# A change to a kernel

A Trainium2 kernel in Tile. Each change is traced through the code before it is run; then its result is given, and at the end why.

## The inputs

From the reference program:

~~~python
D_MODEL = 1024
BATCH = 1
SEQ = 2048
DEPTH = 1
DEC_BATCH = 8
DEC_SEQ = 8
PAST_LEN = 2048
PAGE_SIZE = 128
ATTN_WIDTH = D_MODEL // 2
POOL_WIDTH = D_MODEL - ATTN_WIDTH
HEAD_DIM = 64
N_HEADS = ATTN_WIDTH // HEAD_DIM
N_KV_HEADS = 2
GROUP = N_HEADS // N_KV_HEADS
WINDOW = 128
BLOCK = 128
ROPE_THETA = 10000.0
POOL_WINDOWS = (2, 4, 8, 16)
N_POOL_GROUPS = len(POOL_WINDOWS)
POOL_CG = POOL_WIDTH // N_POOL_GROUPS
POOL_BUF = max(POOL_WINDOWS) - 1
D_FF = 4 * D_MODEL
PLE_DIM = 256
EPS = 1e-6
Q_COLS = N_HEADS * HEAD_DIM
KV_COLS = N_KV_HEADS * HEAD_DIM
IN_COLS = Q_COLS + 2 * KV_COLS + POOL_WIDTH
NEG = -1e30
kernel_name = "hymba_pool_swa_sink_decoder_step"
_drawn_inputs = setup_inputs
def setup_inputs(seed: int = 0) -> dict:
    key = jax.random.key(seed)
    ks = jax.random.split(key, 24)
    f32 = jnp.float32
    nrm = lambda k, s: jax.random.normal(k, s, f32)
    gain = lambda k, n: 1.0 + 0.1 * nrm(k, (DEPTH, n))
    return {
        "x_prompt": nrm(ks[0], (BATCH, SEQ, D_MODEL)),
        "x_sample": nrm(ks[1], (DEC_BATCH, DEC_SEQ, D_MODEL)),
        "state_k": nrm(ks[2], (DEPTH, DEC_BATCH, WINDOW, N_KV_HEADS, HEAD_DIM)),
        "state_v": nrm(ks[3], (DEPTH, DEC_BATCH, WINDOW, N_KV_HEADS, HEAD_DIM)),
        "state_pool": nrm(ks[4], (DEPTH, DEC_BATCH, POOL_BUF, POOL_WIDTH)),
        "p_prompt": nrm(ks[5], (DEPTH, BATCH, SEQ, PLE_DIM)),
        "p_sample": nrm(ks[6], (DEPTH, DEC_BATCH, DEC_SEQ, PLE_DIM)),
        "w_in": nrm(ks[7], (DEPTH, D_MODEL, IN_COLS)) * D_MODEL ** -0.5,
        "attn_sinks": 0.5 * nrm(ks[8], (DEPTH, N_HEADS)),
        "pool_w": nrm(ks[9], (DEPTH, N_POOL_GROUPS, POOL_CG, POOL_CG)) * POOL_CG ** -0.5,
        "pool_scale": gain(ks[10], POOL_WIDTH),
        "g_attn_out": gain(ks[11], ATTN_WIDTH),
        "g_pool_out": gain(ks[12], POOL_WIDTH),
        "w_out": nrm(ks[13], (DEPTH, ATTN_WIDTH + POOL_WIDTH, D_MODEL)) * (ATTN_WIDTH + POOL_WIDTH) ** -0.5,
        "g_pre_mix": gain(ks[14], D_MODEL),
        "g_post_mix": gain(ks[15], D_MODEL),
        "g_pre_mlp": gain(ks[16], D_MODEL),
        "g_post_mlp": gain(ks[17], D_MODEL),
        "w_up": nrm(ks[18], (DEPTH, D_MODEL, D_FF)) * D_MODEL ** -0.5,
        "w_down": nrm(ks[19], (DEPTH, D_FF, D_MODEL)) * D_FF ** -0.5,
        "w_ple": nrm(ks[20], (DEPTH, PLE_DIM, D_MODEL)) * PLE_DIM ** -0.5,
        "w_ple_gate": nrm(ks[21], (DEPTH, D_MODEL, D_MODEL)) * D_MODEL ** -0.5,
        "b_ple_gate": 0.01 * nrm(ks[22], (DEPTH, D_MODEL)),
    }
def setup_inputs(seed=0):
    import zlib
    import numpy as np
    out = dict(_drawn_inputs(seed))
    spreads = {}
    factors = {'attn_sinks': 8.0, 'b_ple_gate': 57.55}
    for name, (base, spread) in spreads.items():
        noise = np.random.default_rng([zlib.crc32(name.encode()), seed]).standard_normal(out[name].shape)
        drawn = base * np.exp(spread * noise) if base else spread * noise
        out[name] = __import__('jax').numpy.asarray(drawn.astype(out[name].dtype))
    for name, factor in factors.items():
        out[name] = (out[name] * factor).astype(out[name].dtype)
    return out
~~~

## The kernel

This version passes the check below. Parts that the changes do not touch are left out, as marked.

~~~python
# ... lines 1 to 5 stand in the diff
from concourse import mybir
from concourse._compat import with_exitstack
F32 = mybir.dt.float32
F32R = mybir.dt.float32r
BF16 = mybir.dt.bfloat16
AF = mybir.ActivationFunctionType
ALU = mybir.AluOpType
PSUM = bass.MemoryType.PSUM
P = 128
D = 1024
SEQ = 2048
NDEC = 8
TDEC = 8
NS = NDEC * TDEC
PAST = 2048
WIN = 128
HD = 64
NH = 8
DFF = 4096
# ... lines 25 to 28 left out
NT = SEQ // P
# ... lines 30 to 33 left out
C_ICNT = C_SMASK + 2 * 192
C_HOT = C_ICNT + 64
C_COLS = C_HOT + 4
ORDER = "f f f f l f a f f p a f f f f f a f p f a f f l a a p"
ORDERW = "e a e f f l f f f f p a f f f e f a f f p a f f f f p a a l"
ORDER1 = "f a f f f l a f f f p f a f f f f f p l f a a a p"
# ... lines 40 to 45 stand in the diff
    c = np.zeros((P, C_COLS), np.float32)
    p = np.arange(P)[:, None]
    j = np.arange(256)[None, :]
    c[:, C_MASK : C_MASK + 256] = np.where((j > p) & (j <= p + P), 0.0, NEG)
    b4, t = p // 32, p % 8
    for q in range(2):
        o = C_SMASK + q * 192
        js = np.arange(P)[None, :]
        c[:, o : o + P] = np.where(js > t, 0.0, NEG)
        jn = np.arange(NS)[None, :]
        ok = (jn // TDEC == q * 4 + b4) & (jn % TDEC <= t)
        c[:, o + P : o + 192] = np.where(ok, 0.0, NEG)
    for g, w in enumerate(POOL_W):
# ... lines 59 to 70 left out
def trunk(ctx: ExitStack, tc: tile.TileContext, i: dict, o: dict):
    nc = tc.nc
    V, A, G, T, SY = nc.vector, nc.scalar, nc.gpsimd, nc.tensor, nc.sync
# ... lines 74 to 76 left out
    p_t = i["p_t"].rearrange("(k p) t -> p k t", p=P)
    w_in, w_out, w_up, w_down = (i[n][0] for n in ("w_in", "w_out", "w_up", "w_down"))
    w_ple, w_gate = i["w_ple"][0], i["w_ple_gate"][0]
    yp = o["y_prompt"][0]
    ys = o["y_sample"].rearrange("b t d -> (b t) d")
    def xrows(t):
        return xs if t < 0 else xp[t * P : (t + 1) * P]
    cp = ctx.enter_context(tc.tile_pool(name="cp", bufs=1))
    dp = ctx.enter_context(tc.tile_pool(name="dp", bufs=1, space=bass.MemoryType.DRAM))
    ident = cp.tile([P, P], F32, name="ident")
    G.memset(ident, 0.0)
    G.affine_select(out=ident, in_=ident, compare_op=ALU.not_equal, fill=1.0, base=0, pattern=[[-1, P]], channel_multiplier=1)
# ... lines 89 to 99 left out
    def queue(out, in_):
        tc.keep_in_program_order(SY.dma_start(out, in_))
    def lo_of(out, full, hi, eng=V):
        eng.tensor_tensor(out=out, in0=full, in1=hi.bitcast(F32), op=ALU.subtract)
    def mm3(ps, lhs, rhs, first, last):
        T.matmul(ps, lhs[0], rhs[0], start=first, stop=False)
        T.matmul(ps, lhs[0], rhs[1], start=False, stop=False)
        T.matmul(ps, lhs[1], rhs[0], start=False, stop=last)
    def rstd_of(pool, ss, n, dim, cols=1):
        r = pool.tile([P, cols], F32, tag="rst", bufs=6, name="rst")
        G.tensor_scalar(out=r[:n], in0=ss, scalar1=1.0 / dim, scalar2=EPS, op0=ALU.mult, op1=ALU.add)
        q = pool.tile([P, cols], F32, tag="rsq", bufs=6, name="rsq")
        G.tensor_tensor(out=q[:n], in0=r[:n], in1=mhalf[:n].to_broadcast([n, cols]) if cols > 1 else mhalf[:n], op=ALU.pow)
        return q
    def pool(stack, name, bufs=1, **k):
        return stack.enter_context(tc.tile_pool(name=name, bufs=bufs, reuse_waits="tile", **k))
    def halves(x):
        return x[:, 0:4], x[:, 4:8]
    class Ring:
        def __init__(self, stack, name, k, **how):
            self.name, self.n, self.stack, self.how = name, 0, stack, how
            self.slots = []
            self.more(k)
        def more(self, k, stack=None):
            for _ in range(k):
                self.slots.append(pool(stack or self.stack, f"{self.name}{len(self.slots)}", **self.how))
# ... lines 126 to 130 left out
        def tile(self, shape, dt, slot=None, **k):
            p = slot or self.slots[self.n % len(self.slots)]
            self.n += slot is None
            return p.tile(shape, dt, tag=self.name, bufs=1, name=self.name, **k)
# ... lines 135 to 138 left out
    def sumsq(few, src, n, junk):
        ss = few.tile([P, 1], F32, tag="ss", bufs=3, name="ss")
        A.activation(out=junk[:n], in_=src, func=AF.Square, accum_out=ss[:n])
        return rstd_of(few, ss[:n], n, D)
    def fold(into, ps, tag="y", bufs=2, rows=512):
        s = into.tile([P, 512], F32, tag=tag, bufs=bufs, name="fold", padded_shape=[P, rows])
        V.tensor_copy(s[:NS], ps[NS:])
        V.tensor_tensor(out=ps[:NS], in0=ps[:NS], in1=s[:NS], op=ALU.add)
    def mmt(t, ps, a, w, first, last, more=False):
# ... lines 148 to 150 left out
        both = (ps, a, w[0])
# ... lines 152 to 156 left out
    def split_into(dst, src, copy, eng=V):
        copy(out=dst[:, 0], in_=src)
        lo_of(dst[:, 1], src, dst[:, 0], eng)
    class Mixed:
        def __init__(self, stack):
            self.wo = [pool(stack, f"wo{k}") for k in range(8)]
            self.msp, self.mrp = pool(stack, "msp"), pool(stack, "mrp")
            self.early = pool(stack, "early")
            self.w, self.m, self.z = {}, {}, {}
# ... lines 166 to 179 left out
        def product(self, t, nh, bank, into=None):
# ... lines 181 to 183 left out
            pab = [bank.tile([P, 512], F32, tag="acc", name="pab") for _ in range(2)]
# ... lines 185 to 211 left out
    with ExitStack() as sa:
        sw = sa.enter_context(ExitStack())
        wp = sw.enter_context(tc.tile_pool(name="wp", bufs=1, reuse_waits="tile"))
        fp = sw.enter_context(tc.tile_pool(name="fp", bufs=2, reuse_waits="tile"))
        ca = sa.enter_context(tc.tile_pool(name="ca", bufs=1, side="right", reuse_waits="tile"))
        pa = sa.enter_context(tc.tile_pool(name="pa", bufs=2, side="right", reuse_waits="tile"))
        scp = sa.enter_context(tc.tile_pool(name="scp", bufs=2, space=PSUM))
        tr = sa.enter_context(tc.tile_pool(name="tr", bufs=2, space=PSUM))
# ... lines 220 to 223 left out
            ps = tr.tile([P, 4, P], F32, tag="tr", name="spin")
# ... lines 225 to 243 left out
        pw = ca.tile([P, 2, 4, P], F32R, name="pw")
        def load_w_in(k, part):
            c0, cw = (0, 768) if part == 0 else (768, 512)
            raw = over.pool.tile([P, cw], F32, tag="raw", bufs=9, name="raw", padded_shape=[P, 768])
# ... lines 248 to 253 left out
            raw, sc = (over.pool.tile([P, 512], F32, tag="raw", bufs=9, name="raw", padded_shape=[P, 768]) for _ in range(2))
# ... lines 255 to 270 left out
            xt = fp.tile([P, 8, P], F32, tag="xt", bufs=2, name="xt")
# ... lines 272 to 288 left out
            cs = fp.tile([P, 128], F32, tag="cs", bufs=2, name="cs")
            r0 = SEQ if t < 0 else t * P
            queue(cs[:n], i["rope"][r0 : r0 + n])
            junk = fp.tile([P, D], BF16, tag="junk", bufs=1, name="junk")
# ... lines 293 to 371 left out
                    ps = tr.tile([P, 4, P], F32R, tag="tr", name="trk")
# ... lines 373 to 383 left out
                        ps = tr.tile([P, 4, P], F32R, tag="tr", name="trq")
# ... lines 385 to 400 left out
                    d = dp.tile([NS, c], F32, name="fresh")
# ... lines 402 to 410 left out
                pr = over.pool.tile([P, 4, 256], F32, tag="pr", bufs=2, name="pr")
# ... lines 412 to 452 left out
            part = over.pool.tile([P, 4, P], F32, tag="part", bufs=1, name="part")
# ... lines 454 to 457 left out
                    ps = tr.tile([P, 4, P], F32, tag="tr", name="trp")
                    for hh in range(4):
                        T.transpose(ps[:, hh, :], pr[:, hh, kb * P : (kb + 1) * P], ident)
                    pt = over.pool.tile([P, 2, 4, P], F32R, tag="pt", bufs=3, name="pt")
# ... lines 462 to 487 left out
            ps = tr.tile([P, 4, P], F32, tag="tr", name="tru")
# ... lines 489 to 560 left out
            ps = tr.tile([P, 512], F32, tag="tr", name="trq")
# ... lines 562 to 616 left out
                pt = tr.tile([P, 2, 2, P], F32, tag="tr", name="trps")
# ... lines 618 to 634 left out
        over_s = tc.tile_pool(name="over_s", bufs=1, side="right", reuse_waits="tile")
# ... lines 636 to 679 left out
        last = iter(())
        for t in range(-1, NT):
# ... lines 682 to 690 left out
            if t < 0:
# ... lines 692 to 696 left out
                over.pool = sa.enter_context(tc.tile_pool(name="over_p", bufs=1, side="right", reuse_waits="tile"))
                run(f)
            else:
                e = split_w_out((t - 3) % 4, (t - 3) // 4) if 3 <= t < 11 else iter(())
                if t == NT - 1:
                    sw.close()
                    s2 = ctx.enter_context(ExitStack())
                    mixed = Mixed(s2)
                    bank = sw.enter_context(tc.tile_pool(name="first", bufs=2, space=PSUM, reuse_waits="tile"))
                    e = mixed.first(bank)
                order = {NT - 2: ORDER1, NT - 1: ORDER2}.get(t, ORDERW if 3 <= t < 11 else ORDER)
                weave(order, a=attention(t, kp, qT, mix, sq), p=p, f=f, l=last, e=e)
                last = finish(t, mix, sq)
        run(last)
        sw.close()
    with ExitStack() as sb:
        acc = pool(sb, "acc", 6, space=PSUM)
        trb = pool(sb, "trb", 2, space=PSUM)
        def pairs_of(tp):
            return (2 * tp, 2 * tp + 1) if tp >= 0 else (-1,)
        def wid(tp):
            return P if tp >= 0 else NS // 2
        def pieces(tp):
            at = tp * P if tp >= 0 else NT // 2 * P
            end, out = at + wid(tp), []
            c = at
            while c < end:
                n = min(end, (c // UP_N + 1) * UP_N) - c
                out.append((c // UP_N, c % UP_N, c - at, n))
                c += n
            return out
        N_BLOCKS = (SEQ + NS) // 2 // UP_N
        A11, A12, A22, S1, S2, S3, S4 = range(7)
        hfd = [dp.tile([P, 7, 4, UP_N], F32, name=f"hfd{b}") for b in range(N_BLOCKS)]
# ... lines 731 to 736 stand in the diff
            eng.tensor_tensor(out=s[:, 2], in0=a11, in1=a21, op=ALU.subtract)
            eng.tensor_tensor(out=s[:, 3], in0=a12, in1=s[:, 1], op=ALU.subtract)
        s2r = sb.enter_context(ExitStack())
        with s2:
            p2 = pool(s2r, "p2", side="right")
            gpost, gmlp = rows_of(p2, "g_post_mix"), rows_of(p2, "g_pre_mlp")
            def mix_out(t, nh):
                if t not in mixed.z:
                    mixed.z[t] = p2.tile([P, D], F32, tag="z", bufs=2, name="z")
                    mixed.load(t)
                for _ in mixed.product(t, nh, acc, p2):
                    pass
            added = {}
            def first_residual(t):
                n = tn(t)
                z = mixed.z[t]
                xt = p2.tile([P, D], F32, tag="xt", bufs=2, name="xt")
                SY.dma_start(xt[:n], xrows(t))
                rs = sumsq(p2, z[:n], n, p2.tile([P, D], BF16, tag="junk", bufs=1, name="junk"))
# ... lines 756 to 758 left out
                rs = sumsq(p2, xt[:n], n, z)
# ... lines 760 to 765 left out
                    ps = trb.tile([P, 4, P], F32, tag="tr", name="trx")
# ... lines 767 to 810 left out
        def products(rounds):
            last = []
            for quads in rounds:
# ... lines 814 to 824 left out
                last = quads
            for q in last:
                q.end()
        with ExitStack() as s3:
# ... lines 829 to 844 left out
            def load_ops(b, ks=OPS):
                o7 = {}
                for k in ks:
                    f = sp3.tile([P, 4, UP_N], F32)
                    SY.dma_start(f, hfd[b][:, k])
                    o7[k] = ops[PLACES[b][OPS.index(k)]].tile([P, 2, 4, UP_N], F32R)
                    split_into(o7[k], f, A.copy)
                return o7
            def space():
                operands(NT // 2 - 1, *late_h)
                s2r.close()
# ... lines 856 to 861 stand in the diff
                def rows(dst, r, c):
                    c0 = j * 256 + c * P
                    SY.dma_start(dst, w_up[r * 512 : (r + 1) * 512, c0 : c0 + P].rearrange("(k p) f -> p k f", p=P))
                def put(src):
                    g = g3.tile([P, 2, 4, P], F32R)
                    split_into(g, src, A.copy)
                    return g
                def diff(t, x, y):
                    V.tensor_tensor(out=t, in0=x, in1=y, op=ALU.subtract)
                rows(b11, 0, 0)
                if b == 0:
                    rows(t3, 0, 1)
# ... lines 874 to 886 left out
            class UpQuad:
                def __init__(self, b, j, o7, w):
                    self.b, self.j, self.o7, self.w = b, j, o7, w
                def begin(self):
                    self.r = p3.tile([P, 2, 2, UP_N], F32, tag="r", bufs=2, name="r")
                    if self.ahead:
                        self.ahead()
                def bank(self):
                    return acc.tile([P, 512], F32, tag="acc", name="up")[:, :UP_N]
                def product(self, ps, op, k, fresh):
                    a, w = self.o7[op], self.w[k]
                    for c in range(4):
                        l = (w[:, 0, c], w[:, 1, c])
                        r = (a[:, 0, c], a[:, 1, c])
                        st = fresh and c == 0
                        T.matmul(ps, l[0], r[0], start=st, stop=False, skip_group_check=not fresh)
                        T.matmul(ps, l[0], r[1], start=False, stop=False, skip_group_check=not fresh)
                        T.matmul(ps, l[1], r[0], start=False, stop=c == 3, skip_group_check=not fresh)
                def snap(self, ps):
                    s = p3.tile([P, UP_N], F32, tag="snap", bufs=4, name="snap")
                    with tc.high_priority():
                        A.copy(out=s, in_=ps)
                    return s
                def out(self, ps, s, h, c):
                    t = p3.tile([P, UP_N], F32, tag="t", bufs=2, name="t")
                    with tc.high_priority():
                        V.tensor_tensor(out=t, in0=ps, in1=s, op=ALU.add)
                        V.scalar_tensor_tensor(out=self.r[:, c, h], in0=t, scalar=0.0, in1=t, op0=ALU.max, op1=ALU.mult)
                def p1(self):
                    self.x = self.bank()
                    self.product(self.x, A11, 0, True)
                    self.s1 = self.snap(self.x)
                def p2(self):
                    y = self.bank()
                    self.product(y, A12, 1, True)
                    self.out(y, self.s1, 0, 0)
                def p6(self):
                    self.product(self.x, S2, 2, False)
                    self.s2 = self.snap(self.x)
                def p7(self):
                    self.z = self.bank()
                    self.product(self.z, S3, 3, True)
                def p5(self):
                    self.product(self.x, S1, 4, False)
                    self.out(self.z, self.snap(self.x), 1, 1)
                def end(self):
# ... lines 933 to 940 left out
                    for tp in range(-1, NT // 2):
                        for blk, off, c0, n in pieces(tp):
                            if blk == self.b:
                                dst = ffd[tp][:, 2 * self.j : 2 * self.j + 2, :, c0 : c0 + n].rearrange("p c h n -> p (c h) n")
                                SY.dma_start(dst, r[:, :, off : off + n])
            def up_rounds():
                todo = [(b, j) for b in range(N_BLOCKS) for j in range(DFF // 256)]
# ... lines 948 to 951 left out
                def begin(k):
                    if k < len(rounds):
                        coming[k] = up_weights(*todo[k])
                        next(coming[k])
# ... lines 956 to 963 left out
                sp3.slots.append(sp_late.slots[0])
                sp3.n = 1
                o7s[0].update(load_ops(0, OPS[5:]))
# ... lines 967 to 969 left out
                behind = {
                    0: {"p6": late_first, "p5": lambda: residual_late(1)},
                    1: {"p6": turn_late, "p5": turn_late},
                    2: {"p2": space},
                }
                for k, r in enumerate(rounds):
# ... lines 976 to 981 stand in the diff
                        q.ahead, q.then = None, {}
                    quads[-1].ahead = ahead
                    quads[-1].then = behind.get(k, {})
                    yield quads
# ... lines 986 to 992 stand in the diff
        raws.how = {}
        raws.more(1)
        turned8 = Ring(sb, "ms", 3)
        def wtile(src):
# ... lines 997 to 1035 stand in the diff
                def quarter(k, c):
                    rows = w_down[g * 512 : (g + 1) * 512, c * 512 : (c + 1) * 512].rearrange("(j k p) f -> k p j f", k=2, p=P)
                    q = raws.tile([P, 2, 512], F32)
                    load = SY.dma_start(q, rows[k])
                    if g > 0:
                        tc.keep_in_program_order(load)
                    return q
                def diff(t, x, y):
                    tc.keep_in_program_order(G.tensor_tensor(out=t, in0=x, in1=y, op=ALU.subtract))
                    return t
                b11, b21 = quarter(0, 0), quarter(1, 0)
                yield wtile(b11)
                yield wtile(b21)
                b12, b22 = quarter(0, 1), quarter(1, 1)
                t1 = diff(b11, b12, b11)
                t2 = diff(raws.tile([P, 2, 512], F32), b22, t1)
# ... lines 1052 to 1073 left out
            class DownQuad:
                def __init__(self, g, tp, o7, w):
                    self.g, self.tp, self.o7, self.w = g, tp, o7, w
                def begin(self):
                    if self.ahead:
                        self.ahead()
                def bank(self):
                    return acc.tile([P, 512], F32, tag="acc", name="dn")
                def product(self, ps, op, k, fresh):
                    m, c0, step = self.o7[op]
                    w = self.w[k]
                    for j in range(2):
                        l = (m[:, 0, c0 + step * j], m[:, 1, c0 + step * j])
                        r = (w[:, 0, j], w[:, 1, j])
                        T.matmul(ps, l[0], r[0], start=fresh and j == 0, stop=False, skip_group_check=not fresh)
                        T.matmul(ps, l[0], r[1], start=False, stop=False, skip_group_check=not fresh)
                        T.matmul(ps, l[1], r[0], start=False, stop=j == 1, skip_group_check=not fresh)
                def add(self, ps, h, c, first=False):
# ... lines 1092 to 1097 left out
                def p1(self):
                    self.x = self.bank()
                    self.product(self.x, A11, 0, True)
                    self.add(self.x, 0, 0, True)
                def p2(self):
                    y = self.bank()
                    self.product(y, A12, 1, True)
                    self.add(y, 0, 0)
                def p6(self):
                    self.product(self.x, S2, 2, False)
                    self.add(self.x, 1, 0, True)
                def p7(self):
                    self.z = self.bank()
                    self.product(self.z, S3, 3, True)
                def p5(self):
                    self.product(self.x, S1, 4, False)
                    self.add(self.x, 1, 1, True)
                    self.add(self.z, 1, 1)
                def end(self):
                    self.product(self.x, S4, 5, False)
# ... lines 1118 to 1123 stand in the diff
                m = few.tile([P, 4, P], F32R, tag="mss", bufs=1, name="mss")
                A.copy(out=m[:, :, :NS], in_=fr)
                lo_of(m[:, :, NS:], fr, m[:, :, :NS])
                return m
            def sample_down(g, w, m):
                def add(ps, c, first):
                    z = zs[-1][:, c * 512 : (c + 1) * 512]
                    with tc.high_priority():
                        if first and g == 0:
                            A.copy(out=z, in_=ps)
                        else:
                            V.tensor_tensor(out=z, in0=ps, in1=z, op=ALU.add)
                def product(ps, odd, wk, first, last, more=False):
                    for j in range(2):
                        mmt(-1, ps, m[:, 2 * j + odd], (wk[:, 0, j], wk[:, 1, j]), first and j == 0, last and j == 1, more)
                x, y = (acc.tile([P, 512], F32, tag="acc", name="dn") for _ in range(2))
# ... lines 1140 to 1146 left out
            def fold_sample():
                z = zs[-1]
                for c in range(2):
                    ns = slice(c * 512, c * 512 + 512)
                    s = few.tile([P, 512], F32, tag="mss", bufs=1, name="fold")
                    V.tensor_copy(s[:NS], z[NS:, ns])
                    V.tensor_tensor(out=z[:NS, ns], in0=z[:NS, ns], in1=s[:NS], op=ALU.add)
            def down_quads():
                n_groups, n_pairs = DFF // 512, NT // 2
                todo = [(g, tp) for g in range(n_groups) for tp in range(n_pairs)]
                ws = {0: list(down_weights(0))}
                held, coming = {0: ff_operands(0, 0)}, {}
                def quad(k):
                    g, tp = todo[k]
                    q = DownQuad(g, tp, held.pop(k), ws[g])
                    def ahead():
# ... lines 1163 to 1165 left out
                        if g == 1 and tp == 7:
                            queue(o["new_k_sample"][0, :, : WIN - TDEC], i["state_k"][0, :, TDEC:])
                            queue(o["new_v_sample"][0, :, : WIN - TDEC], i["state_v"][0, :, TDEC:])
                            queue(o["new_pool_sample"][0, :, : HALO - TDEC], i["state_pool"][0, :, TDEC:])
                        if tp == 0:
                            coming[-1] = sample_operands(g)
                        if tp == 2:
                            sample_down(g, ws[g], coming[-1])
                        if g + 1 < n_groups:
                            if tp >= 2:
                                w = ws.setdefault(g + 1, [])
                                w += islice(coming.setdefault(g + 1, down_weights(g + 1)), 2 if tp == 7 else 1)
                        else:
# ... lines 1179 to 1188 stand in the diff
                for k in range(n - 2):
                    q = quad(k)
                    if k == n - 3:
                        q.then = {"p2": lambda: held.update({n - 1: ff_operands(*todo[n - 1])})}
# ... lines 1193 to 1258 stand in the diff
    ("new_k_prompt", (1, 1, WIN, 2, HD)),
    ("new_v_prompt", (1, 1, WIN, 2, HD)),
    ("new_pool_prompt", (1, 1, HALO, 512)),
    ("new_k_sample", (1, NDEC, WIN, 2, HD)),
    ("new_v_sample", (1, NDEC, WIN, 2, HD)),
    ("new_pool_sample", (1, NDEC, HALO, 512)),
]
_INS = [
    "x_prompt", "x_sample", "state_k", "state_v", "state_pool", "p_prompt", "p_sample", "w_in", "attn_sinks", "pool_w",
    "pool_scale", "g_attn_out", "g_pool_out", "w_out", "g_pre_mix", "g_post_mix", "g_pre_mlp", "g_post_mlp", "w_up",
    "w_down", "w_ple", "w_ple_gate", "b_ple_gate",
# ... lines 1270 to 1297 left out
~~~

## The check

Each version is built for the chip and then run in the instruction-level simulator with its race detector on. The run must end, and the outputs must be finite and agree with the reference within bounds. A version can fail by a data race, a semaphore race, a deadlock, NaN or inf, wrong values, a read of memory that it has not written, or a refusal by the build. The simulator fills memory that was never written with NaN and refuses most reads of bytes that still belong to an earlier tile. Tile gives a tile its slot at its first write; tiles of one tag take their slots in the order in which the code first writes them, while other ready work may be reordered; a deadlock over slots is found when the kernel is built.

## Change 1, to the kernel above

~~~diff
--- before.py
+++ after.py
@@ -1,5 +1,5 @@
 from contextlib import ExitStack, nullcontext
-from itertools import islice, zip_longest
+from itertools import cycle, islice, zip_longest
 import numpy as np
 import concourse.bass as bass
 import concourse.tile as tile
@@ -40,6 +40,8 @@
 ORDER2 = "e a p l a a e l a p e a e p e e"
 ORDER0 = "f a f a a p a a p a a f f f a f p f"
 UP_N = 352
+SPILLED = (1, 2, 3, 4, 5)
+GATE_ORDER = (0, 6, 7, 1, 2, 3, 4, 5)
 def tn(t):
     return NS if t < 0 else P
 def constant_table():
@@ -731,6 +733,9 @@
         ffd = {tp: dp.tile([P, DFF // P, 2, wid(tp)], F32, name=f"ffd{tp + 1}") for tp in range(-1, NT // 2)}
         upt = [dp.tile([P, 4, 4, P], F32, name=f"upt{j}") for j in range(DFF // 256)]
         x1d = {t: dp.tile([P, D], F32, name=f"x1d{t + 1}") for t in range(-1, NT)}
+        gwd = [[dp.tile([P, 2, 2, 512], F32, name=f"gwd{k}{u}") for u in range(2)] for k in range(7)]
+        pld = {tp: [dp.tile([P, 2, 512], F32, name=f"pld{tp + 1}{k}") for k in range(2)] for tp in range(-1, NT // 2)}
+        zd = {tp: dp.tile([P, 2, D], F32, name=f"zd{tp}") for tp in SPILLED}
         def a_sums(eng, s, a11, a12, a21, a22):
             eng.tensor_tensor(out=s[:, 0], in0=a21, in1=a22, op=ALU.add)
             eng.tensor_tensor(out=s[:, 1], in0=s[:, 0], in1=a11, op=ALU.subtract)
@@ -856,6 +861,73 @@
                 for n in ("x0", "x1"):
                     ops[n] = Ring(s3, n, 1)
                 g3.first(3)
+            def gate_sums(st):
+                gw = pool(st, "gw")
+                for c in range(4):
+                    raw = gw.tile([P, 7, 512], F32, tag="raw", bufs=1, name="graw")
+                    b11, b21, t2, t3, t1, b22, t4 = (raw[:, k] for k in range(7))
+                    for dst, r, h in ((b11, 0, 0), (t3, 0, 1), (b22, 1, 1), (b21, 1, 0)):
+                        SY.dma_start(dst, w_gate[r * 512 + c * P : r * 512 + c * P + P, h * 512 : h * 512 + 512])
+                    yield
+                    for t, x, y in ((t1, t3, b11), (t2, b22, t1), (t3, b22, t3), (t4, b21, t2)):
+                        G.tensor_tensor(out=t, in0=x, in1=y, op=ALU.subtract)
+                    yield
+                    for k in range(7):
+                        w = gw.tile([P, 2, 512], F32R, tag="w", bufs=1, name="gw")
+                        split_into(w, raw[:, k], A.copy)
+                        yield
+                        SY.dma_start(gwd[k][c // 2][:, :, c % 2], w.bitcast(F32))
+            def embeddings(st):
+                ep = pool(st, "ep")
+                todo = [(nh, t) for nh in range(2) for t in range(-1, NT)]
+                raw, split, out = {}, {}, {}
+                def load(k):
+                    if k < len(todo):
+                        t = todo[k][1]
+                        n, c0 = tn(t), t * P if t >= 0 else SEQ
+                        raw[k] = ep.tile([P, 2, P], F32, tag="pt", bufs=2, name="pt")
+                        SY.dma_start(raw[k][:, :, :n], p_t[:, :, c0 : c0 + n])
+                def part(k):
+                    if k < len(todo):
+                        n = tn(todo[k][1])
+                        split[k] = ep.tile([P, 2, 2, P], F32R, tag="pe", bufs=2, name="pe")
+                        split_into(split[k][:, :, :, :n], raw.pop(k)[:, :, :n], A.copy)
+                def store(k):
+                    if k in out:
+                        nh, t = todo[k]
+                        h = t % 2 if t >= 0 else 0
+                        SY.dma_start(pld[t // 2][nh ^ h][: tn(t), h], out.pop(k)[: tn(t)])
+                load(0)
+                for k, (nh, t) in enumerate(todo):
+                    if t < 0:
+                        w = ep.tile([P, 2, 2, 512], F32R, tag="w", bufs=1, name="pw")
+                        for c in range(2):
+                            r = ep.tile([P, 512], F32, tag="raw", bufs=1, name="pr")
+                            SY.dma_start(r, w_ple[c * P : c * P + P, nh * 512 : nh * 512 + 512])
+                            yield
+                            split_into(w[:, :, c], r, A.copy)
+                            yield
+                    if k == 0:
+                        part(0)
+                        load(1)
+                        yield
+                    load(k + 2)
+                    part(k + 1)
+                    n = tn(t)
+                    pe = split.pop(k)
+                    ps = trb.tile([P, 512], F32, tag="tr", name="pl")
+                    for c in range(2):
+                        mm3(ps[:n], (pe[:, 0, c, :n], pe[:, 1, c, :n]), (w[:, 0, c], w[:, 1, c]), c == 0, c == 1)
+                    out[k] = ep.tile([P, 512], F32, tag="pl", bufs=2, name="plo")
+                    A.mul(out=out[k][:n], in_=ps[:n], mul=0.5)
+                    store(k - 1)
+                    yield
+                store(len(todo) - 1)
+            def beside():
+                for what in (gate_sums, embeddings):
+                    with ExitStack() as st:
+                        yield from what(st)
+            aside = beside()
             def up_weights(b, j):
                 raw = raw3.tile([P, 7, 4, P], F32)
                 b11, b21, b22, t2, t3, t1, t4 = (raw[:, k] for k in range(7))
@@ -976,6 +1048,8 @@
                     quads = [UpQuad(*r[0], o7s[r[0][0]], held.pop(k))]
                     def ahead(k=k, b=r[-1][0], j=r[-1][1]):
                         begin(1) if k == 0 else prepare(k + 1)
+                        for _ in islice(aside, 2 if k > 2 else 0):
+                            pass
                         if j == DFF // 256 - 2 and b + 1 < N_BLOCKS:
                             o7s[b + 1] = load_ops(b + 1)
                     for q in quads:
@@ -986,7 +1060,15 @@
             products(up_rounds())
         raws = Ring(sb, "raws", 4, side="right")
         zp = pool(sb, "zp", side="right")
-        zs = {t: zp.tile([P, D], F32, name=f"z{t + 1}") for t in range(-1, NT)}
+        zs = {-1: zp.tile([P, D], F32, name="zsample")}
+        zr = Ring(sb, "z", NT // 2, side="right")
+        zr.how = {}
+        pair_rows = {}
+        def rows_at(tp, slot):
+            z = pair_rows[tp] = zr.tile([P, 2, D], F32, slot=zr.slots[slot])
+            zs.update({2 * tp: z[:, 0], 2 * tp + 1: z[:, 1]})
+        for tp in range(NT // 2):
+            rows_at(tp, tp)
         few = pool(sb, "few")
         wr = Ring(sb, "wr", 10)
         wr.slots = [wr.slots[k] for k in (4, 5, 6, 0, 1, 2, 3, 7, 8, 9)]
@@ -997,39 +1079,46 @@
             w = wr.tile([P, 2, 2, 512], F32R)
             split_into(w, src, A.copy)
             return w
-        def gate_unit(load):
-            raw = raws.tile([P, 2, 512], F32)
-            queue(raw, load.rearrange("(k p) f -> p k f", p=P))
-            return wtile(raw)
-        wgs, wps = {}, {}
-        def gate_weights():
-            for nh in range(2):
-                ns = slice(nh * 512, nh * 512 + 512)
-                for u in range(4):
-                    wgs[u, nh] = gate_unit(w_gate[u * 256 : (u + 1) * 256, ns])
-                    yield
-                wps[nh] = gate_unit(w_ple[:, ns])
-                yield
-        gate_loads = gate_weights()
+        def whole(ring, k, shape=(P, 2, 8, P), dt=F32R):
+            return ring.tile(list(shape), dt, slot=ring.slots[k])
+        wg = {}
+        def gate_units(*places):
+            for p in places:
+                k, u = divmod(len(wg), 2)
+                w = wr.tile([P, 2, 2, 512], F32R) if p is None else whole(*p, (P, 2, 2, 512))
+                SY.dma_start(w.bitcast(F32), gwd[k][u])
+                wg[k, u] = w
         gpost = None
-        def second_residual(t):
-            m = turned8.tile([P, 2, 8, P], F32R)
+        opd = {}
+        def second_rows(t, junk):
             n = tn(t)
             z = zs[t]
-            xt = raws.tile([P, D], F32)
+            xt = raws.tile([P, D], F32, slot=raws.slots[0])
             SY.dma_start(xt[:n], x1d[t][:n])
-            rs = sumsq(few, z[:n], n, m.rearrange("p a c n -> p (a c n)")[:, :D])
+            rs = sumsq(few, z[:n], n, junk)
             V.scalar_tensor_tensor(out=z[:n], in0=z[:n], scalar=rs[:n], in1=gpost[:n], op0=ALU.mult, op1=ALU.mult)
-            V.tensor_tensor(out=z[:n], in0=xt[:n], in1=z[:n], op=ALU.add)
+            G.tensor_tensor(out=z[:n], in0=xt[:n], in1=z[:n], op=ALU.add)
+        def turn_rows(t, put):
+            n = tn(t)
             for j in range(2):
                 ps = trb.tile([P, 4, P], F32, tag="tr", name="trx")
                 for c in range(4):
-                    T.transpose(ps[:, c, :n], z[:n, (4 * j + c) * P : (4 * j + c + 1) * P], ident[:n, :n])
-                js = slice(4 * j, 4 * j + 4)
-                lo = m[:, 1, js] if t >= 0 else m[:, 0, js, NS:]
-                A.copy(out=m[:, 0, js, :n], in_=ps[:, :, :n])
-                lo_of(lo, ps[:, :, :n], m[:, 0, js, :n])
-            return m
+                    T.transpose(ps[:, c, :n], zs[t][:n, (4 * j + c) * P : (4 * j + c + 1) * P], ident[:n, :n])
+                put(slice(4 * j, 4 * j + 4), ps[:, :, :n])
+        def gate_sum_operands(tp, h, s, s23, s14, a22):
+            (a11, a12), (a21, b22) = halves(h[:, 0]), halves(h[:, 1])
+            s1, s2 = next(s), next(s)
+            G.tensor_tensor(out=s1, in0=a21, in1=b22, op=ALU.add)
+            G.tensor_tensor(out=s2, in0=s1, in1=a11, op=ALU.subtract)
+            split_into(s23[:, :, 0:4], s2, A.copy)
+            split_into(s14[:, :, 0:4], s1, A.copy)
+            s3 = next(s)
+            G.tensor_tensor(out=s3, in0=a11, in1=a21, op=ALU.subtract)
+            split_into(s23[:, :, 4:8], s3, A.copy)
+            G.tensor_tensor(out=s2, in0=a12, in1=s2, op=ALU.subtract)
+            split_into(s14[:, :, 4:8], s2, A.copy)
+            split_into(a22, b22, A.copy)
+            opd[tp] |= {S2: (s23, 0), S3: (s23, 4), S1: (s14, 0), S4: (s14, 4), A22: (a22, 0)}
         with ExitStack() as s4:
             p4 = pool(s4, "p4")
             def down_weights(g):
@@ -1118,6 +1207,8 @@
                     self.add(self.x, 0, 1, True)
                     self.product(self.z, A22, 6, False)
                     self.add(self.z, 1, 0)
+                    if self.g == DFF // 512 - 1 and self.tp in SPILLED:
+                        SY.dma_start(zd[self.tp], pair_rows[self.tp])
             def sample_operands(g):
                 fr = p4.tile([P, 4, NS], F32, tag="s", bufs=1, name="frs", padded_shape=[P, 4, 256])
                 SY.dma_start(fr, ffd[-1][:, 4 * g : 4 * g + 4].rearrange("p c h n -> p c (h n)"))
@@ -1179,10 +1270,21 @@
                             if tp == 1:
                                 gpost = raws.tile([P, D], F32, slot=raws.slots.pop())
                                 SY.dma_start(gpost, i["g_post_mlp"].to_broadcast([P, D]))
-                            if 2 <= tp <= 4:
-                                next(gate_loads)
+                            if 1 <= tp <= 3:
+                                gate_units(None)
                             if tp == 3:
                                 fold_sample()
+                            if tp in (2, 3):
+                                second_rows(tp - 2, whole(raws, 2, (P, D), F32))
+                            if tp == 4:
+                                first_h.append(whole(zr, 1, (P, 2, 8, P), F32))
+                                t1 = whole(zr, 2)
+                                opd[0] = {A11: (t1, 0), A12: (t1, 4)}
+                                turn_rows(0, lambda js, ps: A.copy(out=first_h[0][:, 0, js], in_=ps))
+                                split_into(t1, first_h[0][:, 0], A.copy)
+                                second_rows(-1, whole(raws, 2, (P, D), F32))
+                            if tp == 5:
+                                turn_rows(1, lambda js, ps: A.copy(out=first_h[0][:, 1, js], in_=ps))
                     q.ahead, q.then = ahead, {}
                     return q
                 n = len(todo)
@@ -1193,66 +1295,206 @@
                     yield [q]
                 q, r = quad(n - 2), quad(n - 1)
                 q.ahead = r.ahead = None
-                def more(k, tile=None):
-                    for _ in islice(gate_loads, k):
-                        pass
-                    if tile is not None:
-                        normed[tile] = second_residual(tile)
-                r.then = {"p2": lambda: more(2, 0), "p6": lambda: more(1), "p7": lambda: more(1), "p5": lambda: more(1)}
+                def sums():
+                    gate_units((zr, 5))
+                    s = (whole(raws, k, (P, 2, 4, P), F32)[:, j] for k in (1, 0) for j in range(2))
+                    gate_sum_operands(0, first_h[0], s, whole(zr, 3), whole(zr, 4), whole(raws, 2, (P, 2, 4, P)))
+                    gate_units((zr, 1), (turned8, 1), None)
+                def sample():
+                    m = whole(raws, 3, (P, 8, P))
+                    opd[-1] = m
+                    def put(js, ps):
+                        A.copy(out=m[:, js, :NS], in_=ps)
+                        lo_of(m[:, js, NS:], ps, m[:, js, :NS])
+                    turn_rows(-1, put)
+                    gate_units(None)
+                r.then = {"p2": sums, "p6": lambda: gate_units(None), "p7": sample, "p5": lambda: gate_units(None, None)}
                 yield [q, r]
-            normed = {}
+            first_h = []
             products(down_quads())
+            gate_units((turned8, 2), None, None)
         with ExitStack() as s5:
             p5 = pool(s5, "p5")
-            def embedding(t):
-                n = tn(t)
-                c0 = t * P if t >= 0 else SEQ
-                pt = p5.tile([P, 2, P], F32, tag="pt", bufs=2, name="pt")
-                SY.dma_start(pt[:, :, :n], p_t[:, :, c0 : c0 + n])
-                pe = p5.tile([P, 2, 2, P], F32R, tag="pe", bufs=2, name="pe")
-                split_into(pe[:, :, :, :n], pt[:, :, :n], A.copy)
-                return pe
             bgate = rows_of(p5, "b_ple_gate")
-            order = [0, 1, -1, *range(2, NT)]
-            pes = [embedding(t) for t in order[:2]]
-            for _ in gate_loads:
-                pass
-            def gate(t, m, pe, end):
-                n = tn(t)
-                def embed(nh):
-                    pl = acc.tile([P, 512], F32, tag="acc", name="pl")
-                    wp = wps[nh]
+            places = cycle([(turned8, 0), (zr, 2), (zr, 3), (zr, 4)])
+            pl_places = [1]
+            def small_sums():
+                while True:
+                    yield p5.tile([P, 4, P], F32, tag="s", bufs=2, name="s")
+            h5 = {}
+            def next_rows(tp, k):
+                second_rows(2 * tp + k, few.tile([P, D], BF16, tag="mss", bufs=1, name="junk"))
+            def next_turn(tp, k):
+                if k == 0:
+                    h5[tp] = p5.tile([P, 2, 8, P], F32, tag="h", bufs=1, name="h")
+                h = h5[tp]
+                turn_rows(2 * tp + k, lambda js, ps: A.copy(out=h[:, k, js], in_=ps))
+                if k == 0:
+                    t1 = whole(*next(places))
+                    opd[tp] = {A11: (t1, 0), A12: (t1, 4)}
+                    split_into(t1, h[:, 0], A.copy)
+            def next_sums(tp):
+                s23, s14 = whole(*next(places)), whole(*next(places))
+                gate_sum_operands(tp, h5.pop(tp), small_sums(), s23, s14, whole(raws, 2, (P, 2, 4, P)))
+            def embedded(tp, k):
+                pl = whole(raws, pl_places[0], (P, 2, 512), F32)
+                pl_places.append(pl_places.pop(0))
+                n = tn(-1) if tp < 0 else P
+                SY.dma_start(pl[:n], pld[tp][k][:n])
+                return pl
+            class GateQuad:
+                def __init__(self, tp, end):
+                    self.tp, self.last = tp, end
+                def begin(self):
+                    self.pl = [embedded(self.tp, 0), None]
+                def bank(self):
+                    return acc.tile([P, 512], F32, tag="acc", name="pg")
+                def product(self, ps, op, k, fresh, cs=slice(0, 512)):
+                    m, c0 = opd[self.tp][op]
+                    for c in range(4):
+                        w = wg[k, c // 2]
+                        l = (m[:, 0, c0 + c], m[:, 1, c0 + c])
+                        r = (w[:, 0, c % 2, cs], w[:, 1, c % 2, cs])
+                        T.matmul(ps[:, cs], l[0], r[0], start=fresh and c == 0, stop=False, skip_group_check=not fresh)
+                        T.matmul(ps[:, cs], l[0], r[1], start=False, stop=False, skip_group_check=not fresh)
+                        T.matmul(ps[:, cs], l[1], r[0], start=False, stop=c == 3, skip_group_check=not fresh)
+                def bias(self, c):
+                    return bgate[:, c * 512 : c * 512 + 512]
+                def place(self):
+                    return p5.tile([P, 512], F32, tag="y", bufs=5, name="y")
+                def snap(self, ps):
+                    s = self.place()
+                    with tc.high_priority():
+                        A.copy(out=s, in_=ps)
+                    G.tensor_tensor(out=s, in0=s, in1=self.bias(0), op=ALU.add)
+                    return s
+                def plus(self, out, ps, s):
+                    with tc.high_priority():
+                        V.tensor_tensor(out=out, in0=ps, in1=s, op=ALU.add)
+                def out(self, h, c, y, cs=slice(0, 512)):
+                    t = 2 * self.tp + h
+                    oc = slice(c * 512 + cs.start, c * 512 + cs.stop)
+                    y = y[:, cs]
+                    A.activation(out=y, in_=y, func=AF.Tanh, scale=0.5)
+                    V.scalar_tensor_tensor(out=y, in0=y, scalar=1.0, in1=self.pl[h ^ c][:, h, cs], op0=ALU.add, op1=ALU.mult)
+                    V.tensor_tensor(out=y, in0=y, in1=zs[t][:, oc], op=ALU.add)
+                    SY.dma_start(yp[t * P : t * P + P, oc], y)
+                def p1(self):
+                    self.x = self.bank()
+                    self.product(self.x, A11, 0, True)
+                    self.s1 = self.snap(self.x)
+                def p2(self):
+                    y = self.bank()
+                    self.product(y, A12, 1, True)
+                    self.plus(self.s1, y, self.s1)
+                    self.out(0, 0, self.s1)
+                def p6(self):
+                    self.product(self.x, S2, 2, False)
+                    self.s2 = self.snap(self.x)
+                def p7(self):
+                    self.z = self.bank()
+                    self.product(self.z, S3, 3, True)
+                def p5(self):
+                    self.product(self.x, S1, 4, False)
+                    y = self.place()
+                    self.plus(y, self.x, self.bias(1))
+                    self.plus(y, self.z, y)
+                    self.out(1, 1, y)
+                    self.pl[1] = embedded(self.tp, 1)
+                def end(self):
+                    self.product(self.x, S4, 5, False)
+                    y = self.place()
+                    self.plus(y, self.x, self.bias(1))
+                    self.out(0, 1, y)
+                    step = 256 if self.last else 512
+                    for c0 in range(0, 512, step):
+                        cs = slice(c0, c0 + step)
+                        self.product(self.z, A22, 6, False, cs)
+                        self.plus(self.s2[:, cs], self.z[:, cs], self.s2[:, cs])
+                        self.out(1, 0, self.s2, cs)
+            class GateSample(GateQuad):
+                def __init__(self):
+                    self.tp, self.last = -1, False
+                def begin(self):
+                    self.pl = [None, None]
+                def product(self, ps, at, k, first, last, more=False):
+                    for c in range(4):
+                        w = wg[k, c // 2]
+                        mmt(-1, ps, opd[-1][:, at + c], (w[:, 0, c % 2], w[:, 1, c % 2]), first and c == 0, last and c == 3, more)
+                def fold_out(self, y, c):
+                    f = self.place()
+                    V.tensor_copy(f[:NS], y[NS:])
+                    V.tensor_tensor(out=y[:NS], in0=y[:NS], in1=f[:NS], op=ALU.add)
+                    y = y[:NS]
+                    G.tensor_tensor(out=y, in0=y, in1=self.bias(c)[:NS], op=ALU.add)
+                    oc = slice(c * 512, c * 512 + 512)
+                    A.activation(out=y, in_=y, func=AF.Tanh, scale=0.5)
+                    V.scalar_tensor_tensor(out=y, in0=y, scalar=1.0, in1=self.pl[c][:NS, 0], op0=ALU.add, op1=ALU.mult)
+                    V.tensor_tensor(out=y, in0=y, in1=zs[-1][:NS, oc], op=ALU.add)
+                    SY.dma_start(ys[:, oc], y)
+                def copied(self, ps):
+                    s = self.place()
+                    with tc.high_priority():
+                        A.copy(out=s, in_=ps)
+                    return s
+                def p1(self):
+                    self.x = self.bank()
+                    self.product(self.x, 0, 0, True, True)
+                    self.s1 = self.copied(self.x)
+                def p2(self):
+                    y = self.bank()
+                    self.product(y, 4, 1, True, True)
+                    self.plus(self.s1, y, self.s1)
+                    self.pl[0] = embedded(-1, 0)
+                    self.fold_out(self.s1, 0)
+                def p6(self):
+                    self.product(self.x, 0, 4, False, False, True)
+                def p7(self):
+                    self.product(self.x, 4, 5, False, True, True)
+                    self.pl[1] = embedded(-1, 1)
+                    self.fold_out(self.copied(self.x), 1)
+                    pl_places.append(3)
+                def p5(self):
+                    pass
+                def end(self):
+                    pass
+            def gate_rounds():
+                q = GATE_ORDER
+                n = len(q)
+                x2 = {0: 0, 1: 6, 2: 7}
+                def load(i):
+                    x2[i] = x2[i - 3]
+                    rows_at(q[i], x2[i])
+                    SY.dma_start(pair_rows[q[i]], zd[q[i]])
+                def both(tp):
                     for k in range(2):
-                        mm3(pl[:n], (pe[:, 0, k, :n], pe[:, 1, k, :n]), (wp[:, 0, k], wp[:, 1, k]), k == 0, k == 1)
-                    return pl
-                for nh in range(2):
-                    cw = 256 if end and nh == 1 else 512
-                    if cw == 256:
-                        pl = embed(nh)
-                    for c0 in range(0, 512, cw):
-                        cs = slice(c0, c0 + cw)
-                        oc = slice(nh * 512 + c0, nh * 512 + c0 + cw)
-                        pg = acc.tile([P, 512], F32, tag="acc", name="pg")[:, :cw]
-                        for k in range(8):
-                            wk = wgs[k // 2, nh]
-                            a = (m[:, 0, k], m[:, 1, k]) if t >= 0 else m[:, 0, k]
-                            mmt(t, pg, a, (wk[:, 0, k % 2, cs], wk[:, 1, k % 2, cs]), k == 0, k == 7)
-                        if t < 0:
-                            fold(p5, pg)
-                        if cw == 512:
-                            pl = embed(nh)
-                        y = p5.tile([P, 512], F32, tag="y", bufs=2, name="y")[:n, :cw]
-                        V.tensor_tensor(out=y, in0=pg[:n], in1=bgate[:n, oc], op=ALU.add)
-                        A.activation(out=y, in_=y, func=AF.Tanh, scale=0.5)
-                        V.scalar_tensor_tensor(out=y, in0=y, scalar=1.0, in1=pl[:n, cs], op0=ALU.add, op1=ALU.mult)
-                        V.scalar_tensor_tensor(out=y, in0=y, scalar=0.5, in1=zs[t][:n, oc], op0=ALU.mult, op1=ALU.add)
-                        yr = ys if t < 0 else yp[t * P : (t + 1) * P]
-                        SY.dma_start(yr[:, oc], y)
-            for k, t in enumerate(order):
-                pe = pes[k] if k < 2 else embedding(t)
-                if k + 1 < len(order):
-                    normed[order[k + 1]] = second_residual(order[k + 1])
-                gate(t, normed.pop(t), pe, k + 1 == len(order))
+                        next_rows(tp, k)
+                for i, tp in enumerate(q):
+                    quad = GateQuad(tp, i == n - 1)
+                    if i == 0:
+                        quad.then = {
+                            "p2": lambda: next_rows(q[1], 0),
+                            "p6": lambda: next_rows(q[1], 1),
+                            "p5": lambda: next_turn(q[1], 0),
+                        }
+                        yield [quad]
+                        quad = GateSample()
+                        quad.then = {"p2": lambda: next_turn(q[1], 1), "p6": lambda: next_sums(q[1]), "p5": lambda: both(q[2])}
+                        yield [quad]
+                        continue
+                    def p2(i=i):
+                        if i + 2 < n:
+                            load(i + 2)
+                        if i + 1 < n:
+                            next_turn(q[i + 1], 0)
+                    quad.then = {"p2": p2}
+                    if i + 1 < n:
+                        quad.then["p6"] = lambda i=i: next_turn(q[i + 1], 1)
+                        quad.then["p7"] = lambda i=i: next_sums(q[i + 1])
+                    if i + 2 < n:
+                        quad.then["p5"] = lambda i=i: both(q[i + 2])
+                    yield [quad]
+            products(gate_rounds())
 _OUTS = [
     ("y_prompt", (1, SEQ, D)),
     ("y_sample", (NDEC, TDEC, D)),
~~~

### Trace

1. The diff by hunk.
 - Imports `cycle`; adds `SPILLED` and `GATE_ORDER`.
 - Adds the DRAM tiles `gwd` (7 x 2), `pld` and `zd`.
 - Adds the generators `gate_sums` (pool "gw"; tags "raw", "w") and `embeddings` (pool "ep", PSUM tag "tr"), chained in `aside`.
 - Round callback `ahead` pulls two steps of `aside` when `k > 2`.
 - `zs` becomes `zsample` plus `zr`, eight one-slot pools of `[P, 2, D]`.
 - `whole`, `gate_units`, `second_rows`, `turn_rows` and `gate_sum_operands` replace the old gate loads and `second_residual`.
 - `DownQuad.end` stores pairs 1 to 5 to `zd`.
 - The last down group gains second-residual and transpose work; `sums` and `sample` hang on the last quad.
 - The gate becomes `GateQuad`, `GateSample` and `gate_rounds`.

2. Do the side jobs finish? `gate_sums` yields 4 x (1 + 1 + 7) = 36 times. `embeddings` yields 34 for tiles, 8 for weights and 1 extra, so 43. That is 79 yields and 80 resumptions, or 40 callbacks. `todo` has 3 x 16 = 48 entries, since (2048 + 64)/2/352 = 3. The grouping into rounds is left out, so the exact callback count cannot be formed, but one round per entry gives 45 callbacks with `k > 2`.

3. Are the weight combinations the ones multiplied? `raw` holds, for k = 0 to 6, b11, b21, t2, t3, t1, b22, t4. The order of differences gives t1 = b12 - b11, t2 = b22 - t1, t3 = b22 - b12, t4 = b21 - t2. `GateQuad` pairs A11 with 0, A12 with 1, S2 with 2, S3 with 3, S1 with 4, S4 with 5 and A22 with 6. The (1,0) block is then x after S2, plus z after S3, plus A22 times t4; the signs agree with the subtractive t4. Closed by `self.product(self.z, A22, 6, False, cs)`.

4. Count of gate units: tp 1 to 3 give 3, `sums` gives 1 + 3, p6 gives 1, `sample` 1, p5 2 and the tail 3. That is 14 = 7 x 2, matching `divmod(len(wg), 2)`. The `None` places number 3 + 1 + 1 + 1 + 2 + 2 = 10, equal to the ten slots of `wr`. The seven weights of group 7 hold the others; the first two yielded are b11 and b21, used in p1 and p2, and the callback sits on r's p2. The remaining yield order is left out.

5. Are the `raws` indices in range? `Ring(..., 4)` and `raws.more(1)` make five slots, and `gpost` pops one, leaving 0 to 3. `whole(raws, 3, (P, 8, P))` takes 8 x 128 x 4 = 4096 bytes, the size of `[P, 2, 512]` F32. `whole(zr, 1, (P, 2, 8, P), F32)` takes 8192 bytes, the same as `[P, 2, D]`. The indices and sizes hold.

6. Is pair 1 out of slot 1 before `first_h` takes it? `first_h.append` runs at tp 4, and the store `SY.dma_start(zd[self.tp], pair_rows[self.tp])` for pair 1 is emitted at its end, rounds earlier. The new tile's first write then waits for that read to finish. Where an earlier quad's `end` falls within a round is left out, so the place of pair 5's store relative to `gate_units((zr, 5))` is not seen.

7. Now `sums`, run by hand. Its scratch is
 `s = (whole(raws, k, (P, 2, 4, P), F32)[:, j] for k in (1, 0) for j in range(2))`.
 Is `whole` called once per k, or once per item? The call stands in the element expression, so Python evaluates it at each `next`. The first `next(s)` makes a tile in `raws.slots[1]` and returns its half 0. The second makes another tile in `raws.slots[1]` and returns half 1 of that one. The third goes to slot 0.

8. Could two live tiles share that slot? `Ring.tile` ends in `p.tile(shape, dt, tag=self.name, bufs=1, ...)`, so each `raws` pool has exactly one buffer under one tag. Each tile fills the whole 4096 bytes. The halves s1 and s2 do not overlap as bytes, but they belong to different tiles, and slots are granted per tile.

9. The order of use in `gate_sum_operands`: 
 `s1, s2 = next(s), next(s)`; 
 `G.tensor_tensor(out=s1, in0=a21, in1=b22, op=ALU.add)` is the first write of tile one, which takes the slot. 
 `G.tensor_tensor(out=s2, in0=s1, in1=a11, op=ALU.subtract)` is the first write of tile two, and reads tile one. 
 `split_into(s14[:, :, 0:4], s1, A.copy)` reads tile one again, twice, through the copy and `lo_of`.
 Tile two gets its slot only when tile one is released, and that release depends on every accessor of tile one. One accessor is the very instruction that needs the slot. The circle has one instruction in it.

10. Does late slot granting help? The slot is taken at the first write, not at `tile()`, so creating both tiles before either is written is harmless. The first write of s2 is still the reader of s1. Reordering does not help either, because no other instruction writes s2 earlier, and moving the `s14` split forward leaves the self-dependence.

11. Does the same helper fail in the later phase? `small_sums` yields `p5.tile(..., tag="s", bufs=2)`. There s1 and s2 hold two slots, and s3 is asked for after the last reads of s1 (`split_into(s14[:, :, 0:4], s1, A.copy)`). That path closes; only pair 0's `sums` path has the fault.

12. Remaining places, briefly. `x2[i] = x2[i - 3]` reloads pair 1 into slot 0, pair 2 into slot 6 and pair 3 into slot 7. The GpSimd operations added read SBUF tiles only (`raw`, `xt`, `h`, `s`, `y`, `z`, `bgate`); PSUM sources go through `A.copy` or `V.tensor_tensor`, in keeping with the Trainium skill's PSUM rule that GpSimd has no access there. The pool "gw" needs 14 KiB for `raw` and 4 KiB for `w`, but the total cannot be formed.

13. Weighing. The one fault found on printed lines is the single-buffer slot asked for twice with both tiles live. `sums` is called unconditionally from `r.then["p2"]`, so every build meets it. No data reaches a simulator first, since a slot cycle is found when the kernel is built. The forecast is a deadlock over `raws.slots[1]`.

Verdict before the run: it deadlocks (chance of passing: 5 in 100).

### Result

The version deadlocked.

~~~text
DeadlockException: Deadlock detected!
Tile z_20048 (needed by I-20049, InstDMACopy from kernel.py::1468) is waiting for a slot of tag 'z' (without tag= or offset=, a tile's tag is its name) of pool 'z0' (bufs=1); all of that tag's slots are held by z_14679.
Tile z_19621 (needed by I-19622, InstDMACopy from kernel.py::1089) is waiting for a slot of tag 'z' (without tag= or offset=, a tile's tag is its name) of pool 'z1' (bufs=1); all of that tag's slots are held by z_19375.
Tile z_20240 (needed by I-20241, InstDMACopy from kernel.py::1468) is waiting for a slot of tag 'z' (without tag= or offset=, a tile's tag is its name) of pool 'z6' (bufs=1); all of that tag's slots are held by z_14685.
Tile z_20432 (needed by I-20433, InstDMACopy from kernel.py::1468) is waiting for a slot of tag 'z' (without tag= or offset=, a tile's tag is its name) of pool 'z7' (bufs=1); all of that tag's slots are held by z_14686.
Tile raws_19605 (needed by I-19607, InstTensorTensor from kernel.py::1112) is waiting for a slot of tag 'raws' (without tag= or offset=, a tile's tag is its name) of pool 'raws1' (bufs=1); all of that tag's slots are held by raws_19604.
Tile raws_20145 (needed by I-20146, InstDMACopy from kernel.py::1343) is waiting for a slot of tag 'raws' (without tag= or offset=, a tile's tag is its name) of pool 'raws3' (bufs=1); all of that tag's slots are held by raws_19657.
Tile raws_19952 (needed by I-19968, InstTensorCopy from kernel.py::160) is waiting for a slot of tag 'raws' (without tag= or offset=, a tile's tag is its name) of pool 'raws2' (bufs=1); all of that tag's slots are held by raws_19603.
Tile h_20050 (needed by I-20056, InstTensorCopy from kernel.py::1331) is waiting for a slot of tag 'h' (without tag= or offset=, a tile's tag is its name) of pool 'p5' (bufs=1); all of that tag's slots are held by h_19848.
[cut]
~~~

## Trying a fix

Steps 7 to 10 found this fault. The message's raws_19605, wanted by the InstTensorTensor I-19607 in pool raws1, is the second tile that `sums` makes in that pool; raws_19604 is the first there, and I-19607 reads it. The repair must supply one tile for both halves. The message is cut.

~~~diff
--- before.py
+++ after.py
@@ -1298,5 +1298,5 @@
                 def sums():
                     gate_units((zr, 5))
-                    s = (whole(raws, k, (P, 2, 4, P), F32)[:, j] for k in (1, 0) for j in range(2))
+                    s = (w[:, j] for k in (1, 0) for w in (whole(raws, k, (P, 2, 4, P), F32),) for j in range(2))
                     gate_sum_operands(0, first_h[0], s, whole(zr, 3), whole(zr, 4), whole(raws, 2, (P, 2, 4, P)))
                     gate_units((zr, 1), (turned8, 1), None)
~~~

The first two items now come from one tile in `raws.slots[1]`, and the third makes the only tile in slot 0, so the instruction that reads s1 needs no new slot. The other printed waits are likely to follow once `sums` completes. A hidden fault may show: `embedded(-1, k)` loads both halves of `pld[-1][k]`, while `store` writes only half 0 for the sample. Nothing reads the loaded half 1 afterwards, but the load itself may be refused. Chance of passing: 50 in 100.

The patched version produced NaN or inf.

~~~text
NonfiniteError: pld00_5571 has 32768 nan elements, 50%
~~~

### A second try, on top of the first

The first try's cause was right and its patch held: the slot fault is gone, and a fault that it hid now shows. The message names `pld00`, that is `pld[-1][0]`. In `embeddings`, `store` writes the sample with h = 0 and `tn(-1)` = 64 rows, so only `[:64, 0]` of that `[P, 2, 512]` tile is written. `embedded` then loads `pld[tp][k][:n]` with n = 64 and both halves: 64 x 2 x 512 = 65536 elements. Half 1 holds 64 x 512 = 32768 of them, all unwritten, which is the 50% in the message. The line of the change at fault is the load in `embedded`. The repair must bound the load to half 0 for the sample, the only half that `fold_out` reads. This also covers `pld[-1][1]`, the same slip; pairs fill both halves.

~~~diff
--- before.py
+++ after.py
@@ -1340,6 +1340,6 @@
                 pl = whole(raws, pl_places[0], (P, 2, 512), F32)
                 pl_places.append(pl_places.pop(0))
-                n = tn(-1) if tp < 0 else P
-                SY.dma_start(pl[:n], pld[tp][k][:n])
+                n, hs = (tn(-1), 1) if tp < 0 else (P, 2)
+                SY.dma_start(pl[:n, :hs], pld[tp][k][:n, :hs])
                 return pl
             class GateQuad:
~~~

The sample's load now moves 64 x 1 x 512 written elements, and `fold_out` reads exactly `self.pl[c][:NS, 0]`. Pairs keep the full load, and `store` writes both of their halves under key `nh ^ h`, matching `self.pl[h ^ c][:, h]`. No tile, slot or space total changes. The schedule built once already, and the remaining risk is a later wrong value or race in the gate rounds, which the run had not reached in full. Chance of passing: 83 in 100.

The patched version passed the check.

The run confirms the two patches together; the second was not run alone, and the patched version was not run on a chip. The one-tile-per-k generator cures the slot cycle. The narrower load ends the read of the unwritten half 1, which no printed line used. The second patch therefore changes no output value: it removes a needless read that the check refuses. Nothing of the change is given up. That the other printed waits followed from `sums` was a guess in the first try, and the build bears it out.

## Why change 1 failed

The deciding rule is that a slot passes on only after every accessor of its tile. The one buffer is printed in `Ring.tile` (`bufs=1`); the release rule is Tile's. On the printed lines before the change no generator handed out parts of a `raws` tile: `gate_unit` and `second_residual` each asked for one tile per call.

A second fault showed once the build ended. The simulator fills memory that was never written with NaN, and a load that covers such bytes fails the check even when no later instruction uses them. A tile in DRAM that is stored in parts may be loaded only over the parts that were stored. Before the change the sample's embedding did not pass through DRAM: `embed` made it in PSUM and was read over `[:n]`.

On a chip. The build stops while the instructions are being ordered, so no program exists and nothing reaches a chip.

The trace in hindsight. The forecast was right. Steps 7 to 9 decided it.

Recounted, the numbers hold: 36 + 43 = 79 yields, 48 entries, 14 gate units, 10 `None` places, 4096 and 8192 bytes. Step 12 is false in one detail: PSUM is not read by `A.copy` and `V.tensor_tensor` alone, since `A.mul(out=out[k][:n], in_=ps[:n], mul=0.5)` reads it too; that is still not GpSimd, so its conclusion stands. Steps 12 and 13 also missed the unwritten half of `pld[-1]` that `embedded` loads. It stands on printed lines, and the first try's run stopped on it.

Steps 2, 4 and 6 leaned partly on left-out lines (round grouping, later weight order, place of `end`) and said so. Step 11's claim that `small_sums` with `bufs=2` is free of the cycle is borne out: the patched version leaves that generator as it was and passes.

To carry over. When scratch tiles are handed out by a generator over a ring of one-buffer slots, check whether the allocation runs once per item, and whether any access of the earlier tile in a slot is the first write of the next tile there, or must wait for it. When a tile is stored in parts, check that each load covers only parts that were stored, the odd-sized case included.
